# A change to a kernel

A Trainium2 kernel in raw Bass. Each change is traced through the code before it is run; then its result is given, and at the end why.

## The inputs

From the reference program:

~~~python
D_MODEL = 2048
BATCH = 1
SEQ = 256
DEPTH = 1
MIX_WIDTH = D_MODEL
MLA_WIDTH = D_MODEL // 2
HGRN_WIDTH = MIX_WIDTH - MLA_WIDTH
MLA_HEADS = 8
MLA_V_DIM = MLA_WIDTH // MLA_HEADS
MLA_NOPE_DIM = 128
MLA_ROPE_DIM = 64
MLA_Q_RANK = D_MODEL // 4
MLA_KV_RANK = D_MODEL // 8
ROPE_BASE = 10000.0
Q_BLOCK = 128
HGRN_HEADS = 8
HGRN_KEY_DIM = 128
HGRN_VAL_DIM = HGRN_WIDTH // HGRN_HEADS
HGRN_QK_WIDTH = HGRN_HEADS * HGRN_KEY_DIM
HGRN_CHUNK = 64
D_FF = 4 * D_MODEL
NORM_EPS = 1e-6
N_MOD = 6
IN_WIDTH = MLA_Q_RANK + MLA_KV_RANK + MLA_ROPE_DIM + 3 * HGRN_QK_WIDTH + 2 * HGRN_WIDTH
GRID_W = 64
WIN_R = 8
WIN_C = 16
ATTN_HEADS = 8
HEAD_DIM = 128
D_ATTN = ATTN_HEADS * HEAD_DIM
D_CONV = D_MODEL // 2
CONV_WIDTH = 31
CONV_PAD = CONV_WIDTH // 2
D_FF_2 = -(-8 * D_MODEL // (3 * 256)) * 256
EPS = 1e-6
IN_SPLITS = [D_ATTN, D_ATTN, D_ATTN, D_CONV, D_CONV, D_MODEL, D_MODEL]
N_IN = sum(IN_SPLITS)
_drawn_inputs = setup_inputs
def setup_inputs(seed=0):
    out = dict(first_inputs(seed))
    for name, value in second_inputs(seed + 1).items():
        if name != "x":
            out[name + "_2"] = value
    return out
def setup_inputs(seed=0):
    import zlib
    import numpy as np
    out = dict(_drawn_inputs(seed))
    spreads = {}
    factors = {'post_mix_g': 2.77,
     'pre_mlp_g': 2.831,
     'post_mlp_g': 2.819,
     'q_norm_g': 8.0,
     'kv_norm_g': 5.683,
     'hgrn_norm_g': 12.739,
     'hgrn_lb_logits_fwd': 3.093,
     'hgrn_lb_logits_bwd': 3.414,
     'rpb_2': 2.677,
     'conv_ln_b_2': 3.74,
     'b_dw_2': 2.782}
    for name, (base, spread) in spreads.items():
        noise = np.random.default_rng([zlib.crc32(name.encode()), seed]).standard_normal(out[name].shape)
        drawn = base * np.exp(spread * noise) if base else spread * noise
        out[name] = __import__('jax').numpy.asarray(drawn.astype(out[name].dtype))
    for name, factor in factors.items():
        out[name] = (out[name] * factor).astype(out[name].dtype)
    return out
~~~

## The kernel

This version passes the check below. Parts that the changes do not touch are left out, as marked.

~~~python
from contextlib import ExitStack
import numpy as np
import concourse.bass as bass
from concourse import mybir
F32 = mybir.dt.float32
F32R = mybir.dt.float32r
I32 = mybir.dt.int32
U8 = mybir.dt.uint8
ALU = mybir.AluOpType
ACT = mybir.ActivationFunctionType
AX = mybir.AxisListType
P = 128
T = 256
D = 2048
DT = D // P
# ... lines 16 to 19 left out
NW = 512
SLOTS = 4
MW = 1024
BLOCKS = D // NW
# ... lines 24 to 31 left out
N_MOD = 6
MLA_SCALE = 192 ** -0.5
NA_SCALE = 128 ** -0.5
GRID_W, WIN_C, WIN_R, GRID_ROWS = 64, 16, 8, 4
RPB_H, RPB_W = 2 * WIN_R - 1, 2 * WIN_C - 1
TAPS = 31
PAD = TAPS // 2
# ... lines 39 to 74 left out
        later, earlier = blocks[:, 1].ravel()[None], blocks[:, 0].ravel()[None]
# ... lines 76 to 126 left out
def build(nc, d, out):
    ctx = ExitStack()
    with ctx:
# ... lines 130 to 149 left out
        acts = place("acts", [P, DT, 2, T], F32R)
# ... lines 151 to 158 left out
        mods = place("mods", [P, N_MOD * DT], F32)
        gains = place("gains", [P, DT], F32)
        lb = place("lb", [P, 4, HEADS], F32)
        ring = place("ring", [P, 4, T], F32)
# ... lines 163 to 177 left out
        ps = ctx.enter_context(nc.psum_tensor("ps", [P, 8, 512], F32))
# ... lines 179 to 225 left out
        bias = place("bias", [P, 2, HEADS, GRID_ROWS, GRID_W], F32, big + 72 * size_tile)
# ... lines 227 to 304 left out
        scale_used, shift_used, gains_ready = sem("scale_used"), sem("shift_used"), sem("gains_ready")
# ... lines 306 to 310 left out
        mods_done = sem("mods_done")
# ... lines 312 to 351 left out
        def column(name, i=0, n=1):
            return cols[:, COLUMN[name] + i:COLUMN[name] + i + n]
# ... lines 354 to 369 left out
        class Split:
            def __init__(self, src, tiles, dst):
                self.src, self.tiles, self.dst = src, tiles, dst
                self.hi = count("split_hi", tiles // 2)
                self.lo = count("split_lo", tiles // 2)
        class Attention:
            def __init__(self, v, v_tok, prob, prob_t, dst, scale, bias=None, lag=1):
# ... lines 377 to 379 left out
                self.scale, self.bias = scale, bias
# ... lines 381 to 383 left out
                self.biased = count("att_biased", UNITS if bias is not None else 0)
# ... lines 385 to 388 left out
                self.turned = count("att_turned", UNITS)
                self.moved = count("att_moved", UNITS)
                self.out = count("att_out", HEADS)
                self.hi = count("att_hi", HEADS)
                self.lo = count("att_lo", HEADS)
        class Tokens:
            def __init__(self, y, row, gain=None, partial=False, row_landed=None, stream=True):
                self.y, self.row, self.gain, self.partial, self.stream = y, row, gain, partial, stream
                self.row_mm = count("row_mm", 1 if row_landed is None else 0)
                self.row_moved = count("row_moved", 4 if row_landed is None else 0)
                self.row_ready = self.row_moved(4) if row_landed is None else (row_landed, 16)
# ... lines 400 to 406 left out
                self.power = count("w_squared", 8 if stream else 0)
        class Turn:
            def __init__(self, xh, gain, shift=None, parked=None, halves=2):
                self.xh, self.gain, self.shift, self.parked = xh, gain, shift, parked
# ... lines 411 to 413 left out
                self.turned = count("xh_turned", DT)
                self.ring = count("h_ring", DT if shift else 0)
                self.hi = count("h_high", DT)
                self.lo = count("h_low", DT)
        row_3_landed, row_4_landed = sem("row_3_landed"), sem("row_4_landed")
        t_1 = Turn(xh_0, gains, (mods, 0), x_turned, 1)
        att1 = Attention(kv1[:, :, 1, :], v1_tok, prob1, prob1_t, att_out, MLA_SCALE, lag=2)
        o_1 = Tokens(y_1, row_1, gate_col, True)
        t_2 = Turn(xh_1, gains, (mods, 3 * DT))
        o_2 = Tokens(y_2, row_2, gate_col, True)
        t_3 = Turn(y_2, column("mix_pre_g_2", 0, DT))
        att2 = Attention(None, v2_tok, prob2, prob2_t, heads_2, NA_SCALE, bias, lag=2)
        s_conv = Split(zc, HEADS, acts[:, HEADS:2 * HEADS])
        s_merged = Split(gate2, DT, acts)
        o_3 = Tokens(y_3, row_3, row_landed=row_3_landed)
        t_4 = Turn(y_3, column("ffn_pre_g_2", 0, DT))
        o_4 = Tokens(y_4, row_4, row_landed=row_4_landed, stream=False)
        last_of = {"w_or": o_1, "down_1": o_2, "out_2": o_3, "down_2": o_4}
        by_tokens = {"w_oa": o_1, "w_or": o_1, "down_0": o_2, "down_1": o_2, "out_2": o_3, "down_2": o_4}
# ... lines 433 to 440 left out
        def added_at(o, half, quarter):
            return o.added(ADDED.index((half, quarter)) + 1 if o.stream else 4 * half + quarter + 1)
# ... lines 443 to 467 left out
        bias_rows = bias[:].rearrange("p s h i c -> p (s h i c)").rearrange("p (n w) -> p n w", w=512)
        block = ctx.enter_context(nc.Block())
        @block.sync
        def _(sp):
            sp.dma_start(consts[:, :], d["consts"]).then_inc(loads, 16)
            for dst, src in vector_loads(d, v_rows, early=True):
                sp.dma_start(dst, src).then_inc(loads, 16)
# ... lines 475 to 489 left out
            def chunk(ph, it, j, first):
# ... lines 491 to 493 left out
                if free is not None:
# ... lines 495 to 497 left out
                src = lin_.w[row:row + kn * P, bass.ds(panel * lin_.step + lin_.col0, lin_.width)]
                slot = j % SLOTS
                to = wide[0][:, slot, 0:kn, 0:lin_.width] if lin_.by_token else w_raw[:, slot, 0:kn, 0:lin_.width]
                sp.dma_start(to, src.rearrange("(k p) n -> p k n", p=P)).then_inc(landed[slot], 16)
            def side(ph, it, n, section, r, i):
# ... lines 503 to 505 left out
                elif n == 0:
                    sp.wait_ge(scale_used, BLOCKS * BLOCK_PIECES)
                    sp.wait_ge(shift_used, 2 * BLOCKS * BLOCK_PIECES)
# ... lines 509 to 512 left out
            for n in range((BLOCKS + 1) * BLOCK_PIECES + 2):
                if n < BLOCKS * BLOCK_PIECES:
# ... lines 515 to 534 left out
                half, quarter = divmod(g, 4)
                cut = slice(quarter * NW, (quarter + 1) * NW)
                sp.wait_ge(*o_4.added(g + 1))
                sp.dma_start(out[0, half * P:(half + 1) * P, cut], y_4[:, half, cut]).then_inc(out_stored, 16)
            sp.wait_ge(out_stored, 8 * 16)
        @block.gpsimd
        def _(pool):
            pool.dma_start(masks_i[:, :], d["masks"]).then_inc(late_loads, 16)
            for dst, src in vector_loads(d, v_rows, early=False):
# ... lines 544 to 549 stand in the diff
                for i in range(GRID_ROWS):
                    src = bass.AP(d["rpb_2"].tensor,
                                  (i - r + WIN_R - 1) * RPB_W + WIN_C - 1 - (GRID_W - 1),
                                  [[1, GRID_W], [RPB_H * RPB_W, HEADS], [1, GRID_W]])
                    rows = slice((r % 2) * GRID_W, (r % 2 + 1) * GRID_W)
                    pair = r * GRID_ROWS + i
                    pool.wait_ge(chunk_used, chunk_seq(by_name["in_c"], pair // 4, 2 * (pair % 4)) + 1)
                    pool.dma_start(bias[rows, r // 2, :, i, :], src).then_inc(bias_landed, 16)
            pool.wait_ge(ln_norm, 2 * HEADS)
# ... lines 559 to 562 left out
        def _(pe):
# ... lines 564 to 593 left out
            def token_chunk(ph, j, halves=(0, 1)):
# ... lines 595 to 599 left out
                for k in range(kn):
                    at_first, at_last = j == ids[0] and k == 0, j == ids[-1] and k == kn - 1
                    hi, lo = (wide[i][:, slot, k, 0:lin_.width] for i in (1, 2))
                    for half in halves:
                        o = ps[:, bank + half, 0:lin_.width]
                        a_hi, a_lo = (lin_.act[:, k0 + k, i, half * P:(half + 1) * P] for i in range(2))
                        pe.matmul(o, a_hi, hi, start=at_first, stop=False, skip_group_check=True)
                        pe.matmul(o, a_hi, lo, start=False, stop=False, skip_group_check=True)
                        mm = pe.matmul(o, a_lo, hi, start=False, stop=at_last, skip_group_check=True)
# ... lines 609 to 612 left out
            def token_panel(ph, b):
                lin_ = ph.body[b][0]
                seq = panel_seq(ph, 0, b)
                if ph.name == "in_v":
                    pe.wait_ge(mods_done, BLOCKS)
# ... lines 618 to 623 left out
                for j in ids[:len(ids) - len(by_half)]:
                    if b == 0 and ph.name in ready:
                        pe.wait_ge(*ready[ph.name](sum(ph.chunks[j][1:])))
                    token_chunk(ph, j)
                    beside(ph, j, True)
                for half in range(2):
                    for j in by_half:
                        token_chunk(ph, j, (half,))
# ... lines 632 to 638 stand in the diff
                        mm = pe.transpose(ps[:, 4 + k // 2 % 4, c:c + P], t.xh[:, half, k * P:(k + 1) * P], ident)
                    mm.then_inc(t.turned.sem, 1)
            def turn_first(t):
                for k in range(4):
                    pe.wait_ge(*t.scaled(1))
                    pe.transpose(ps[:, 4 + k // 2 % 4, k % 2 * T:k % 2 * T + P], t.xh[:, 0, k * P:(k + 1) * P], ident)
            def spread_row(o):
                for k in range(DT):
                    mm = pe.matmul(ps[:, 4 + k // 4, (k % 4) * P:(k % 4 + 1) * P],
                                   o.gain[:, k:k + 1].to_broadcast([P, P]), ident, start=True, stop=True)
# ... lines 649 to 651 left out
            ready = {
                "uq": lambda k: (lat_lo, 6), "up_0": t_2.lo, "in_c": t_3.lo, "gate_up": t_4.lo,
                "w_oa": att1.lo, "w_or": lambda k: (h_lo, -(-k // 4)), "att_o": att2.lo,
                "conv_o": lambda k: s_conv.lo(k // 2), "out_2": lambda k: s_merged.lo(k // 2),
# ... lines 656 to 658 left out
            turns = {"up_0": t_2, "in_c": t_3, "gate_up": t_4}
# ... lines 660 to 664 left out
            def attention_step(a, scores, u):
                def pv(h):
                    pe.wait_ge(*a.moved(2 * h + 2))
                    if h >= 1:
                        pe.wait_ge(*a.lo(h))
# ... lines 670 to 678 left out
                if 0 <= v < UNITS:
# ... lines 680 to 685 left out
                    mm.then_inc(a.turned.sem, 1)
# ... lines 687 to 696 left out
            def beside(ph, j, first):
# ... lines 698 to 700 left out
                if ph.name == "in_f":
# ... lines 702 to 711 left out
                    if j in (31, 32):
                        pe.wait_ge(*att1.lo(HEADS))
# ... lines 714 to 720 left out
                if ph.name == "w_or" and j == 3:
                    pe.wait_ge(gate_ready, 1)
                    pe.wait_ge(h_out, 2)
                    spread_row(o_1)
# ... lines 725 to 738 left out
                if ph.name == "att_o" and 1 <= j <= 4:
                    for k in (2 * j - 2, 2 * j - 1):
                        pe.wait_ge(ln_sq, k + 1)
                        pe.matmul(ps[:, 5, 0:T], ones[:, :], ring[:, k % 4, :], start=k == 0,
# ... lines 743 to 765 left out
            def block_columns(block):
                pe.wait_ge(shift_used, 2 * BLOCK_PIECES * (block + 1))
                if block:
                    pe.wait_ge(mods_done, block)
# ... lines 770 to 778 left out
            def turn_x(half):
                for quarter in range(4):
# ... lines 781 to 787 left out
                    mm.then_inc(t_1.turned.sem, 2)
            def opening_chunk(block, c):
                ph, j = phases[0], 6 * block + c
                pe.wait_ge(*t_1.lo(ph.chunks[j][1] + 2))
# ... lines 792 to 830 left out
            def turn_latent():
                pe.wait_ge(summed, 3)
                pe.wait_ge(lat_scaled, 4)
                for k in range(7):
                    for half in range(2):
                        src = q_tok[:, half, k * P:(k + 1) * P] if k < 4 else \
# ... lines 837 to 853 left out
            def diagonal():
                pe.wait_ge(summed, summed_all("in_f"))
                pe.wait_ge(mods_done, 8)
# ... lines 857 to 926 left out
            def before_up_0():
# ... lines 928 to 932 left out
                pe.wait_ge(mods_done, 10)
# ... lines 934 to 943 left out
            def before_att_o():
                pe.wait_ge(conv_step, TAPS * HEADS)
                pe.wait_ge(*att2.lo(HEADS))
# ... lines 947 to 970 left out
        def _(act):
            def round_chunk(ph, it, j, first):
# ... lines 973 to 977 left out
                if free is not None:
                    act.wait_ge(chunk_used, free)
                if lin_.by_token:
                    act.copy(wide[1][:, slot, 0:kn, 0:lin_.width],
                             wide[0][:, slot, 0:kn, 0:lin_.width]).then_inc(hi_ready, 1)
                else:
                    act.copy(w_hi[:, slot, 0:kn, 0:lin_.width],
# ... lines 985 to 990 left out
            def evict(ph, it, b, first):
# ... lines 992 to 1000 left out
                act.copy(half_sum[:, pair, 0:n, :], ps[:, 2 * pair:2 * pair + n, T:2 * T]).then_inc(half_ready, 1)
# ... lines 1002 to 1006 left out
            def token_squares(ph, b):
# ... lines 1008 to 1010 left out
                if kind in ("tokens_raw", "tokens_part"):
# ... lines 1012 to 1015 left out
                    act.copy(o, ps[:, bank:bank + 2, 0:lin_.width]).then_inc(summed, 1)
# ... lines 1017 to 1025 left out
                for half in range(2):
                    if b or half:
                        act.wait_ge(*o.squared(2 * b + half))
                    if kind == "tokens":
                        if half == 1:
                            act.wait_ge(*o.weighed(b + 1))
                        src = ps[:, 2 * bank_pair(ph, b) + half, :]
                    else:
                        src = o.y[:, half, b * NW:(b + 1) * NW]
                    if o.stream and b >= 2 and half == 0 and o.partial:
                        act.wait_ge(*o.power(2 * (b - 1)))
                    if o.stream and b >= 1 and not o.partial:
                        act.wait_ge(*o.power(2 * (b - 1) + half))
                    act.activation(square, src, ACT.Square,
# ... lines 1040 to 1045 left out
            def weighed_square(o, b, half, after=None):
                last = b == D // NW - 1
                act.wait_ge(*o.squared(after if after is not None else 2 * b + 4 if o.partial else 2 * b + 3 + half))
                if 2 * b + half:
                    act.wait_ge(*o.power(2 * b + half))
                if o.partial:
                    act.wait_ge(*o.weighed(4 + half if last else b + 1))
                    src = y_last(o, half) if last else o.y[:, half, b * NW:(b + 1) * NW]
                else:
                    act.wait_ge(*weighed_at(o, b, half))
                    src = o.y[:, half, b * NW:(b + 1) * NW]
                act.activation(square, src, ACT.Square, scale=D ** -0.5,
                               accum_out=parts[:, half, 1, b:b + 1]).then_inc(o.power.sem, 1)
# ... lines 1059 to 1068 left out
            def latent_scale():
                act.wait_ge(lat_stat, 4)
                for b, (tok, rank) in enumerate(((q_tok, Q_RANK), (kv_tok, KV_RANK))):
                    for half in range(2):
                        act.activation(tok[:, half, 0:rank], tok[:, half, 0:rank], ACT.Identity,
                                       scale=lat_root[:, b, half:half + 1]).then_inc(lat_scaled, 1)
            def latent_high():
                act.wait_ge(lat_turned, 1)
                for k in LATENT_ORDER:
                    src = ps[:, k % 4, k // 4 * T:(k // 4 + 1) * T]
                    if k == 6:
                        act.copy(kr[ROPE:P, :], src[ROPE:P]).then_inc(kr_moved, 1)
                    else:
                        act.activation(lat[:, k, 0, :], src, ACT.Identity, scale=latent_gain(k)).then_inc(lat_hi, 1)
            def keep_row(o):
                for i in range(4):
                    act.wait_ge(*o.row_mm(1))
                    act.copy(o.row[:, i * NW:(i + 1) * NW], ps[:, 4 + i, :]).then_inc(o.row_moved.sem, 1)
# ... lines 1087 to 1090 left out
            def turn_norm(t):
# ... lines 1092 to 1098 left out
                for i, half, cut in sorted(pieces(), key=lambda p: p[1]):
                    act.activation(t.xh[:, half, cut], x_tok[:, half, cut], ACT.Identity,
                                   scale=x_root[:, half:half + 1]).then_inc(t.scaled.sem, 1)
            def square_last(o, ph, half):
                b = ph.n_panels - 1
                act.wait_ge(*o.squared(2 * b + half))
                if o.stream:
                    act.wait_ge(*o.power(7 if half else 5))
                if o.partial:
# ... lines 1108 to 1111 left out
                    src = o.y[:, half, b * NW:(b + 1) * NW]
                else:
# ... lines 1114 to 1116 left out
                        act.wait_ge(*o.first_half(1))
                    src = ps[:, 2 * bank_pair(ph, b) + half, :]
                act.activation(square, src, ACT.Square,
                               accum_out=y_sums[:, half, b:b + 1]).then_inc(o.squared.sem, 1)
            def scale_half(o, t, half, quarter):
                act.wait_ge(*t.stat(3 * half + 3))
                act.wait_ge(*added_at(o, half, quarter))
                cut = slice(quarter * NW, (quarter + 1) * NW)
                act.activation(t.xh[:, half, cut], x_tok[:, half, cut], ACT.Identity,
# ... lines 1126 to 1137 stand in the diff
                act.activation(ap, ap, ACT.Sqrt).then_inc(stat.sem, 1)
            def split_tiles(s, first, end):
                for k in range(first, end, 2):
                    act.copy(s.dst[:, k:k + 2, 0, :], s.src[:, k:k + 2, :]).then_inc(s.hi.sem, 1)
            def move_values(tok, turned, moved):
                flat = tok.rearrange("p s h d -> p (s h d)")
                for i in range(4):
                    act.wait_ge(*turned(4 * i + 4))
                    act.copy(flat[:, i * 512:(i + 1) * 512], ps[:, 4 + i, :]).then_inc(moved.sem, 1)
            def attention_step(a, u):
                if u < UNITS:
                    act.wait_ge(*a.maxed(2 * u + 2))
                    if u >= 2:
                        act.wait_ge(*a.turned(u - 1))
                    src = ps[:, 4 + u % 2, 0:T] if a.bias is None else a.prob[:, u % 2, :]
                    act.activation(a.prob[:, u % 2, :], src, ACT.Exp, bias=small[:, u, 1:2],
                                   scale=a.scale if a.bias is None else 1.0,
                                   accum_out=small[:, u, 2:3]).then_inc(a.exped.sem, 1)
                if 2 <= u < UNITS + 2:
                    v = u - 2
                    h, half = divmod(v, 2)
                    act.wait_ge(*a.turned(v + 1))
                    if h >= 2:
                        act.wait_ge(*a.out(h - 1))
                    act.copy(a.prob_t[:, h % 2, :, half * P:(half + 1) * P],
                             ps[:, 6, 0:T].rearrange("p (s q) -> p s q", s=2)).then_inc(a.moved.sem, 1)
                if u >= 4 and u % 2 == 0 and (u - 4) // 2 < HEADS:
                    h = (u - 4) // 2
                    act.wait_ge(*a.out(h + 1))
                    act.copy(a.dst[:, h, 0, :], ps[:, 7, 0:T]).then_inc(a.hi.sem, 1)
            def beside(ph, it, j, first):
# ... lines 1169 to 1181 left out
                if ph.name == "w_or":
                    if j == 6:
                        keep_row(o_1)
# ... lines 1185 to 1190 left out
                if ph.name == "att_o":
                    if 2 <= j <= 5:
                        for k in (2 * j - 4, 2 * j - 3):
# ... lines 1194 to 1196 left out
                            act.activation(ring[:, k % 4, :], zc[:, k, :], ACT.Square).then_inc(ln_sq, 1)
# ... lines 1198 to 1201 left out
                    if j in (12, 13):
                        for k in range(4 * j - 48, 4 * j - 44):
                            act.wait_ge(ln_norm, k + 1)
                            act.activation(cb[:, k, :], zc[:, k, :], ACT.Sigmoid,
                                           bias=column("conv_ln_b_2", k)).then_inc(ln_sig, 1)
# ... lines 1207 to 1214 left out
            def move_vectors(tiles):
                for t in tiles:
                    rows = min(P, N_COLUMNS - t * P)
                    act.wait_ge(cols_turned, tiles[-1] + 1)
                    act.copy(cols[:, t * P:t * P + rows],
                             ps[:, 4 + t // 4, (t % 4) * P:(t % 4) * P + rows]).then_inc(cols_moved, 1)
            def start():
                move_vectors([0])
                act.wait_ge(cols_moved, 1)
                act.activation(silu_c[:, 0:DT], column("c", 0, DT), ACT.Sigmoid).then_inc(c_sig, 1)
# ... lines 1225 to 1227 left out
                for half in range(2):
                    for quarter in range(4):
                        act.wait_ge(*t_1.turned(8 * half + 2 * quarter + 2))
                        act.copy(x_turned[:, 4 * quarter:4 * quarter + 4, half * P:(half + 1) * P],
# ... lines 1232 to 1235 left out
                for block in range(1, BLOCKS + 1):
# ... lines 1237 to 1239 left out
                    act.copy(scale_row, ps[0:1, 6, :]).then_inc(row_out, 1)
                    act.wait_ge(gains_ready, block)
                    for k in range(4 * block - 4, 4 * block):
                        act.activation(acts[:, k, 0, :], x_turned[:, k, :], ACT.Identity, scale=gains[:, k:k + 1],
                                       bias=mods[:, k:k + 1]).then_inc(t_1.hi.sem, 1)
# ... lines 1245 to 1249 left out
            def forget_step(j):
# ... lines 1251 to 1259 left out
                if j in (34, 35, 38, 39):
# ... lines 1261 to 1264 left out
                    for h in range(4 * quad, 4 * quad + 4):
                        act.activation(f[:, h, :], f[:, h, :], ACT.Identity, scale=lb[:, 2 * i + 1, h:h + 1],
                                       bias=lb[:, 2 * i, h:h + 1]).then_inc(f_done, 1)
            def hgrn_step(g):
                if g == 4:
                    flat = a_diag[:].rearrange("p h s t -> p (h s t)")
                    act.wait_ge(diag_mm, 16)
                    for i in range(4):
                        act.copy(flat[:, i * 512:(i + 1) * 512], ps[:, 4 + i, :]).then_inc(diag_moved, 1)
                if g == 22:
                    flat = a_off[:].rearrange("p s h t -> p (s h t)")
                    for i in range(4):
                        act.wait_ge(off_mm, 4 * i + 4)
                        act.copy(flat[:, i * 512:(i + 1) * 512], ps[:, 4 + i, :]).then_inc(off_moved, 1)
                    act.wait_ge(summed, summed_all("in_hg"))
                    act.activation(hb[:, :, :], hg[:, :, :], ACT.Sigmoid).then_inc(hg_sig, 1)
                if g == 24:
                    flat = qb[:].rearrange("p h t -> p (h t)")
                    squared = kf[:].rearrange("p h t -> p (h t)")
                    for i in range(4):
                        cut = slice(i * 512, (i + 1) * 512)
                        act.wait_ge(ho_mm, 2 * i + 2)
                        act.copy(flat[:, cut], ps[:, 4 + i, :]).then_inc(ho_moved, 1)
# ... lines 1288 to 1291 left out
                if g == 29:
                    for i in range(2):
                        heads = slice(4 * i, 4 * i + 4)
                        act.wait_ge(h_out, 2 * i + 2)
                        act.copy(acts[:, HEADS + 4 * i:HEADS + 4 * i + 4, 0, :], qb[:, heads, :]).then_inc(h_hi, 1)
# ... lines 1297 to 1344 left out
        def _(dve):
            count = [0]
            def link(ins):
                ins.then_inc(dve_chain, 1)
                count[0] += 1
                dve.wait_ge(dve_chain, count[0])
            def remainder(ph, it, j):
# ... lines 1352 to 1356 left out
                dve.tensor_tensor(low[cut], raw[cut], high[cut].bitcast(F32), ALU.subtract).then_inc(lo_ready, 1)
# ... lines 1358 to 1410 left out
            def modulation(ph, it, first, n, section, r, i):
# ... lines 1412 to 1416 left out
                if first and r == 0:
                    ins = dve.tensor_scalar(acc, mod_w[:, slot, :], c, None, ALU.mult)
                else:
                    dve.wait_ge(side_products, piece_seq(ph, it, n) - 1)
                    ins = dve.scalar_tensor_tensor(acc, mod_w[:, slot, :], c, acc, ALU.mult, ALU.add)
                ins.then_inc(side_products, 1)
            def convolution(tile, n, done):
                tap = (PAD, *range(PAD), *range(PAD + 1, TAPS))[n]
                shift = tap - PAD
                to, end = max(0, -shift), min(T, T - shift)
                w = cols[:, bass.ds(tile + (COLUMN["w_dw_2"] + tap * HEADS), 1)]
                z_ = z[:, bass.ds(tile, 1), to + shift:end + shift]
                o = zc[:, bass.ds(tile, 1), to:end]
                if n == 0:
                    ins = dve.tensor_scalar(o, z_, w, cols[:, bass.ds(tile + COLUMN["b_dw_2"], 1)],
                                            ALU.mult, ALU.add)
                else:
                    dve.wait_ge(conv_step, done)
                    ins = dve.scalar_tensor_tensor(o, z_, w, o, ALU.mult, ALU.add)
                ins.then_inc(conv_step, 1)
            def evict(ph, it, b, first):
# ... lines 1438 to 1468 left out
                else:
# ... lines 1470 to 1475 left out
                    hi = lin_.out[:, tiles, 0, :]
                    dve.tensor_scalar(hi, tmp, 1.0, None, ALU.mult).then_inc(extra, 1)
                    dve.wait_ge(extra, ex + 2)
                    dve.tensor_tensor(lin_.out[:, tiles, 1, :], tmp, hi.bitcast(F32), ALU.subtract).then_inc(extra, 1)
            def token_evict(ph, b):
# ... lines 1481 to 1488 left out
                if kind == "tokens_add":
                    dve.tensor_tensor(o.y[:, :, cut], o.y[:, :, cut], ps[:, bank:bank + 2, :],
                                      ALU.add).then_inc(summed, 1)
                    if b and o is not o_1:
# ... lines 1493 to 1516 left out
            def cross(o, b, half):
                last = b == D // NW - 1
                if o is o_1 and b == 0 and half == 0:
# ... lines 1520 to 1530 left out
            def stream_root(o, t, half):
                r = y_root[:, half:half + 1]
                dve.wait_ge(*o.crossed(7 + half))
                dve.wait_ge(*o.power(7 + half))
                link(dve.tensor_reduce(whole[:, half, :], parts[:, half, :, :], AX.X, ALU.add))
                link(dve.tensor_scalar(whole[:, half, 1:2], whole[:, half, 1:2], r, whole[:, half, 0:1],
                                       ALU.mult, ALU.add))
                link(dve.tensor_scalar(mean_x[:, half:half + 1], whole[:, half, 1:2], r, mean_x[:, half:half + 1],
# ... lines 1539 to 1541 left out
            def inverse_root(sums, ap, stat, squared):
                dve.wait_ge(*squared(8))
                link(dve.tensor_reduce(mean_x[:, :], sums[:, :, :], AX.X, ALU.add))
                link(dve.tensor_scalar(mean_x[:, :], mean_x[:, :], 1.0 / D, None, ALU.mult))
                dve.tensor_scalar(ap, mean_x[:, :], EPS, None, ALU.add).then_inc(stat.sem, 1)
                invert_root(ap, stat)
            def half_root(sums, ap, stat, half):
                link(dve.tensor_reduce(ap[:, half:half + 1], sums[:, half, :], AX.X, ALU.add))
# ... lines 1550 to 1555 left out
            def add_last(o, ph, half):
                b = ph.n_panels - 1
                if o.partial:
# ... lines 1559 to 1563 left out
                    ins = dve.tensor_tensor(y, y, ps[:, 2 * bank_pair(ph, b) + half, :], ALU.add)
                    ins.then_inc(*((summed, 1) if half else (o.half_added.sem, 1)))
            def weigh_last(o, ph, half):
# ... lines 1567 to 1574 left out
                else:
                    ins = dve.tensor_tensor(y, ps[:, 2 * bank_pair(ph, b) + half, :], row, ALU.mult)
                    ins.then_inc(*((summed, 1) if half else (o.weighed.sem, 1)))
# ... lines 1578 to 1582 left out
                for quarter in quarters:
                    cut = slice(quarter * NW, (quarter + 1) * NW)
                    y = y_last(o, half) if o.partial and quarter == 3 else o.y[:, half, cut]
                    dve.scalar_tensor_tensor(to[:, half, cut], y, y_root[:, half:half + 1],
                                             x_tok[:, half, cut], ALU.mult, ALU.add).then_inc(o.added.sem, 1)
            def turn_low(o, t, before, ph):
                for k in range(DT + 2):
                    if k in (2, 6):
                        residual(o, before, x_tok, 0, [2 + k // 4])
# ... lines 1592 to 1615 stand in the diff
                if o.partial:
                    weigh(o, 2)
                    cross(o, 2, 0)
                add_last(o, before, 0)
                if o.partial:
                    weigh_last(o, before, 0)
                    cross(o, 2, 1)
                dve.wait_ge(*o.squared(7))
                half_root(y_sums, y_root, o.stat, 0)
# ... lines 1625 to 1666 left out
                                      ALU.add).then_inc(lat_stat, 1)
                dve.wait_ge(lat_stat, 3)
                dve.reciprocal(lat_root[:, :, :], lat_root[:, :, :]).then_inc(lat_stat, 1)
            def latent_low():
                dve.wait_ge(kr_moved, 1)
                for k, rounded in LATENT_ROUNDED.items():
                    dve.wait_ge(lat_hi, rounded)
                    dve.scalar_tensor_tensor(lat[:, k, 1, :], ps[:, k % 4, k // 4 * T:(k // 4 + 1) * T], latent_gain(k),
# ... lines 1675 to 1682 stand in the diff
            def split_tiles(s, first, end):
                for k in range(first, end, 2):
                    dve.wait_ge(*s.hi(k // 2 + 1))
                    dve.tensor_tensor(s.dst[:, k:k + 2, 1, :], s.src[:, k:k + 2, :],
                                      s.dst[:, k:k + 2, 0, :].bitcast(F32), ALU.subtract).then_inc(s.lo.sem, 1)
            def attention_step(a, u):
                if u < UNITS:
                    dve.wait_ge(*a.scores(u + 1))
                    src = ps[:, 4 + u % 2, 0:T]
                    if a.bias is not None:
                        if u >= 2:
                            dve.wait_ge(*a.turned(u - 1))
                        h, half = divmod(u, 2)
                        dve.scalar_tensor_tensor(
                            a.prob[:, u % 2, :], src, a.scale,
                            a.bias[:, half, h, :, :].rearrange("p i c -> p (i c)"),
                            ALU.mult, ALU.add).then_inc(a.biased.sem, 1)
                        dve.wait_ge(*a.biased(u + 1))
                        src = a.prob[:, u % 2, :]
                    dve.tensor_reduce(small[:, u, 0:1], src, AX.X, ALU.max).then_inc(a.maxed.sem, 1)
                    dve.wait_ge(*a.maxed(2 * u + 1))
                    dve.tensor_scalar(small[:, u, 1:2], small[:, u, 0:1],
                                      -(a.scale if a.bias is None else 1.0), None,
# ... lines 1706 to 1713 left out
                if u >= 4 and u % 2 == 0 and (u - 4) // 2 < HEADS:
                    h = (u - 4) // 2
                    dve.wait_ge(*a.hi(h + 1))
                    dve.tensor_tensor(a.dst[:, h, 1, :], ps[:, 7, 0:T], a.dst[:, h, 0, :].bitcast(F32),
                                      ALU.subtract).then_inc(a.lo.sem, 1)
# ... lines 1719 to 1725 left out
            def layer_norm_step(j):
# ... lines 1727 to 1731 left out
                if 1 <= j <= 4:
                    for k in (2 * j - 2, 2 * j - 1):
                        dve.tensor_tensor(zc[:, k, :], zc[:, k, :], mean[:, :], ALU.subtract).then_inc(ln_center, 1)
# ... lines 1735 to 1740 left out
                if 10 <= j <= 11:
                    for k in range(4 * j - 40, 4 * j - 36):
                        dve.scalar_tensor_tensor(zc[:, k, :], zc[:, k, :], column("conv_ln_g_2", k), rstd[:, :],
                                                 ALU.mult, ALU.mult).then_inc(ln_norm, 1)
                if j in (13, 14):
                    for k in range(4 * j - 52, 4 * j - 48):
                        dve.wait_ge(ln_sig, k + 1)
                        dve.wait_ge(ln_norm, k + 1)
                        dve.scalar_tensor_tensor(zc[:, k, :], zc[:, k, :], column("conv_ln_b_2", k), cb[:, k, :],
# ... lines 1750 to 1753 left out
            def take_mods(groups, before, bank=4):
                dve.wait_ge(mod_mm, before + groups)
                at_ = 8 * before
                dve.tensor_tensor(mods[:, at_:at_ + 8 * groups], ps[:, bank, 0:8 * groups],
                                  column("b_mod", at_, 8 * groups), ALU.add).then_inc(mods_done, groups)
                dve.wait_ge(mods_done, before + groups)
            def start():
# ... lines 1761 to 1763 left out
                dve.tensor_tensor(silu_c[:, DT:2 * DT], silu_c[:, 0:DT], column("c", 0, DT),
                                  ALU.mult).then_inc(c_silu, 1)
                dve.wait_ge(c_silu, 1)
                for block in range(BLOCKS + 1):
# ... lines 1768 to 1770 left out
                    for p in range(BLOCK_PIECES):
                        if block < BLOCKS:
# ... lines 1773 to 1779 left out
                        if block == 0 and p == 6:
                            dve.wait_ge(late_loads, 16 * N_LATE)
                            link(dve.tensor_copy(masks[:].rearrange("p a l t -> p (a l t)"), masks_i[:, :]))
            def shift_piece(block, p):
# ... lines 1784 to 1789 left out
                for k in range(2):
                    w, c = tile[:, slot, k * NW:(k + 1) * NW], silu_c[:, DT + 2 * p + k:DT + 2 * p + k + 1]
                    if p == 0 and k == 0:
                        ins = dve.tensor_scalar(acc, w, c, None, ALU.mult)
                    else:
                        dve.wait_ge(shift_used, 2 * n + k)
                        ins = dve.scalar_tensor_tensor(acc, w, c, acc, ALU.mult, ALU.add)
                    ins.then_inc(shift_used, 1)
            def take_block(block):
                k = slice(4 * block, 4 * block + 4)
                dve.wait_ge(mod_mm, block + 1)
                link(dve.tensor_tensor(mods[:, DT + 4 * block:DT + 4 * block + 4], ps[:, 7, 0:4],
                                       column("b_mod", DT + 4 * block, 4), ALU.add))
                dve.tensor_tensor(mods[:, k], ps[:, 7, 4:8], column("b_mod", 4 * block, 4),
                                  ALU.add).then_inc(mods_done, 1)
                dve.wait_ge(mods_done, block + 1)
                dve.scalar_tensor_tensor(gains[:, k], mods[:, DT + 4 * block:DT + 4 * block + 4], 1.0,
                                         column("pre_mix_g", 4 * block, 4), ALU.add, ALU.mult).then_inc(gains_ready, 1)
                dve.wait_ge(gains_ready, block + 1)
            def apply_block(block):
# ... lines 1810 to 1812 left out
                else:
                    dve.wait_ge(*t_1.lo(4 * block))
                for k in tiles:
                    dve.tensor_scalar(ring[:, k % 4, :], x_turned[:, k, :], gains[:, k:k + 1], mods[:, k:k + 1],
                                      ALU.mult, ALU.add).then_inc(t_1.ring.sem, 1)
                for k in tiles:
                    dve.wait_ge(*t_1.ring(k + 1))
                    dve.wait_ge(*t_1.hi(k + 1))
                    dve.tensor_tensor(acts[:, k, 1, :], ring[:, k % 4, :], acts[:, k, 0, :].bitcast(F32),
                                      ALU.subtract).then_inc(t_1.lo.sem, 1)
            def forget_step(j):
                if j == 29:
                    for i, name in enumerate(("hgrn_lb_logits_fwd", "hgrn_lb_logits_bwd")):
                        dve.tensor_tensor(lb[:, 2 * i, :], column(name, 0, HEADS), column(name, HEADS, HEADS),
                                          ALU.subtract).then_inc(lb_diff, 1)
# ... lines 1828 to 1842 left out
            def hgrn_step(g):
# ... lines 1844 to 1872 left out
                if g in (30, 31):
# ... lines 1874 to 1876 left out
                    dve.tensor_tensor(acts[:, tiles, 1, :], qb[:, 4 * i:4 * i + 4, :],
                                      acts[:, tiles, 0, :].bitcast(F32), ALU.subtract).then_inc(h_lo, 1)
# ... lines 1879 to 1926 left out
            def rope(i):
# ... lines 1928 to 1933 left out
                turned = ps[r, 4 + i % 4, 0:n * T].rearrange("p (h t) -> p h t", t=T)
                sin, cos = (cos_sin[r, k:k + 1, :].to_broadcast([ROPE, n, T]) for k in (1, 0))
                dve.tensor_tensor(rot[r, 0:n, :], turned, sin, ALU.mult).then_inc(rot_done, 1)
# ... lines 1937 to 1965 left out
def follow_stream(eng, phases, split, evict, hooks, beside, opening=None, boundary=None, boundaries=()):
    def run(ph, it, first, before, after):
        for b in range(len(ph.body)):
            ids = chunk_ids(ph, b)
            turned = first and b == 0 and ph.name in boundaries
# ... lines 1971 to 1994 left out
    before = None
    for ph, after in zip(phases, [*phases[1:], None]):
# ... lines 1997 to 2001 left out
        before = (ph, ph.iters - 1, last, ph.iters == 1)
def chunk_ids(ph, b):
    return [j for j, (bb, _, _) in enumerate(ph.chunks) if bb == b]
def vector_loads(d, v_rows, early):
    for name, rows in VECTORS:
        src = d[name].rearrange("a (r p) -> (a r) p", p=P) if name != "w_dw_2" else \
# ... lines 2008 to 2036 left out
~~~

## The check

Each version is built for the chip and then run in the instruction-level simulator with its race detector on. The run must end, and the outputs must be finite and agree with the reference within bounds. A version can fail by a data race, a semaphore race, a deadlock, NaN or inf, wrong values, a read of memory that it has not written, or a refusal by the build. The simulator fills memory that was never written with NaN and refuses most reads of bytes that still belong to an earlier tile.

## Change 1, to the kernel above

~~~diff
--- before.py
+++ after.py
@@ -544,6 +544,15 @@
                 pool.dma_start(dst, src).then_inc(late_loads, 16)
             pool.dma_start(pos_i[ROPE:P, :],
                            d["positions"][0:1, :].to_broadcast([ROPE, T])).then_inc(pos_landed, 16)
+            tile, c0 = t_2.shift
+            pool.wait_ge(mods_done, 10)
+            pool.wait_ge(*o_1.power(8))
+            for k in range(DT):
+                if k >= 4:
+                    pool.wait_ge(*t_2.lo(k - 3))
+                pool.wait_ge(*t_2.hi(k + 1))
+                pool.tensor_scalar(ring[:, k % 4, :], acts[:, k, 0, :].bitcast(F32), tile[:, c0 + k:c0 + k + 1], None,
+                                   ALU.subtract).then_inc(t_2.ring.sem, 1)
             pool.wait_ge(summed, summed_all("down_1"))
             pool.wait_ge(*t_3.turned(DT))
             for r in range(GRID_ROWS):
@@ -632,7 +641,7 @@
             def turn(t, tiles):
                 for k in tiles:
                     if k >= 8 and k % 2 == 0:
-                        pe.wait_ge(*(t.ring if t.shift else t.lo)(k - 6))
+                        pe.wait_ge(*t.lo(k - 6))
                     pe.wait_ge(*t.scaled(2 * (k // 4) + 2))
                     for half in (range(2) if k >= 4 else (1,)):
                         c = k % 2 * T + half * P
@@ -1126,12 +1135,19 @@
                                scale=x_root[:, half:half + 1]).then_inc(t.scaled.sem, 1)
             def turn_high(t, tiles):
                 for k in tiles:
+                    src = ps[:, 4 + k // 2 % 4, k % 2 * T:(k % 2 + 1) * T]
+                    act.wait_ge(*t.turned((k | 1) + 1))
                     if t.shift is not None:
-                        act.wait_ge(*t.ring(k + 1))
-                        act.copy(acts[:, k, 0, :], ring[:, k % 4, :]).then_inc(t.hi.sem, 1)
+                        tile, c0 = t.shift
+                        if k in (2, 6):
+                            act.wait_ge(*added_at(o_1, k // 4, 2))
+                        if k == 0:
+                            act.wait_ge(mods_done, 10)
+                            act.wait_ge(gains_ready, BLOCKS + 1)
+                        act.activation(acts[:, k, 0, :], src, ACT.Identity, scale=t.gain[:, k:k + 1],
+                                       bias=tile[:, c0 + k:c0 + k + 1]).then_inc(t.hi.sem, 1)
                     else:
-                        act.wait_ge(*t.turned((k | 1) + 1))
-                        act.activation(acts[:, k, 0, :], ps[:, 4 + k // 2 % 4, k % 2 * T:(k % 2 + 1) * T], ACT.Identity,
+                        act.activation(acts[:, k, 0, :], src, ACT.Identity,
                                        scale=t.gain[:, k:k + 1]).then_inc(t.hi.sem, 1)
             def root(ap, stat, half=0):
                 act.wait_ge(*stat(3 * half + 1))
@@ -1592,24 +1608,17 @@
                         residual(o, before, x_tok, 1, [2 + k // 4])
                     if k in (6, 10, 14):
                         remainder(ph, 0, k // 4)
-                    if t.shift is not None and k < DT:
-                        tile, c0 = t.shift
-                        if k >= 4:
-                            dve.wait_ge(*t.lo(k - 3))
-                        dve.wait_ge(*t.turned((k | 1) + 1))
-                        src = ps[:, 4 + k // 2 % 4, k % 2 * T:(k % 2 + 1) * T]
-                        dve.tensor_scalar(ring[:, k % 4, :], src, t.gain[:, k:k + 1],
-                                          tile[:, c0 + k:c0 + k + 1], ALU.mult, ALU.add).then_inc(t.ring.sem, 1)
                     if k >= 2:
                         n = k - 2
-                        dve.wait_ge(*t.hi(n + 1 if t.shift else (n | 1) + 1))
-                        hi = acts[:, n, 0, :].bitcast(F32)
+                        src = ps[:, 4 + n // 2 % 4, n % 2 * T:(n % 2 + 1) * T]
                         if t.shift is not None:
-                            ins = dve.tensor_tensor(acts[:, n, 1, :], ring[:, n % 4, :], hi, ALU.subtract)
+                            dve.wait_ge(*t.ring(n + 1))
+                            less = ring[:, n % 4, :]
                         else:
-                            src = ps[:, 4 + n // 2 % 4, n % 2 * T:(n % 2 + 1) * T]
-                            ins = dve.scalar_tensor_tensor(acts[:, n, 1, :], src,
-                                                           t.gain[:, n:n + 1], hi, ALU.mult, ALU.subtract)
+                            dve.wait_ge(*t.hi((n | 1) + 1))
+                            less = acts[:, n, 0, :].bitcast(F32)
+                        ins = dve.scalar_tensor_tensor(acts[:, n, 1, :], src, t.gain[:, n:n + 1], less,
+                                                       ALU.mult, ALU.subtract)
                         ins.then_inc(t.lo.sem, 1)
                 dve.wait_ge(*t.lo(DT))
             def boundary(o, t, before, ph):
@@ -1675,8 +1684,9 @@
                                              lat[:, k, 0, :].bitcast(F32), ALU.mult,
                                              ALU.subtract).then_inc(lat_lo, 1)
             def scale_gain(name, scale):
-                link(dve.scalar_tensor_tensor(gains[:, :], mods[:, scale * DT:(scale + 1) * DT], 1.0,
-                                              column(name, 0, DT), ALU.add, ALU.mult))
+                dve.scalar_tensor_tensor(gains[:, :], mods[:, scale * DT:(scale + 1) * DT], 1.0,
+                                         column(name, 0, DT), ALU.add, ALU.mult).then_inc(gains_ready, 1)
+                dve.wait_ge(gains_ready, BLOCKS + 1)
             def gate_gain(name, gate):
                 dve.tensor_tensor(gate_col[:, :], mods[:, gate * DT:(gate + 1) * DT],
                                   column(name, 0, DT), ALU.mult).then_inc(gate_ready, 1)
~~~

### Trace

1. The hunks, in order.
- GpSimd: a new loop of 16 `tensor_scalar` ops reads `acts[:, k, 0, :]` and `mods` column `c0 + k` (c0 = 48) and writes `ring[:, k % 4, :]`. It waits on `mods_done`, `o_1.power`, `t_2.lo` and `t_2.hi`, and increments `t_2.ring`.
- PE `turn`: the wait before reusing a bank becomes `t.lo(k - 6)` for every Turn.
- ACT `turn_high`: with a shift it now reads PSUM bank `4 + k // 2 % 4`, with `gains` as scale and `mods` as bias. New waits are on `turned`, `o_1.added`, `mods_done` and `gains_ready`.
- DVE `turn_low`: the ring producer goes. The low part reads PSUM and `ring[:, n % 4]` after `t.ring(n + 1)`.
- DVE `scale_gain`: `link` is replaced by an increment of `gains_ready` and a wait for 5.

2. Arithmetic and operands. The ring slot holds hi − shift, so low = src·gain − (hi − shift) = (src·gain + shift) − hi, which is the old quantity up to fp32 rounding. The GpSimd op names `ring`, `acts` and `mods`, all in SBUF, with `ring` F32 and the input bitcast to F32. The DVE op has one PSUM tensor input, `src`. The ACT form with pointer scale and bias into `acts[:, k, 0, :]` is an SBUF write and a PSUM read, both allowed to ScalarE. The `mods` columns are 48 to 63, inside 96.

3. The bank map for `t_2`. Tile k sits in bank `4 + k // 2 % 4`, columns `k % 2 * T` onward, on all 128 partitions.
- k = 0, 1: bank 4, columns 0:256 and 256:512.
- k = 2, 3: bank 5. k = 6, 7: bank 7.
- k = 8, 9: bank 4 again. k = 14, 15: bank 7.

Each even/odd pair shares one 2 KiB bank. Before the change, DVE alone read these banks on the shift path, since ACT copied from `ring`. Now ACT and DVE both read them.

4. Can DVE's read of tile n overlap ACT's read of tile n + 1 in the same bank?
- n = 0: DVE waits `t.ring(1)`. GpSimd raises it after `pool.wait_ge(*t_2.hi(k + 1))` with k = 0, which is `hi(1)`. That orders DVE after ACT's tile 0 only.
- ACT's tile 1 reads bank 4, columns 256:512, after `turned(2)`, the same wait as tile 0. It has no wait on `ring` or `lo`.
- DVE then reads bank 4, columns 0:256. No semaphore chain ties this to the completion of ACT's tile 1, which would be `hi(2)`.
- The unshifted path closes exactly this with `dve.wait_ge(*t.hi((n | 1) + 1))`: `hi(2)` for n = 0. The shift path now waits on neither `hi((n | 1) + 1)` nor `ring((n | 1) + 1)`.
- The Trainium skill, "PSUM — Partial Sum Buffer", states that two engines on the same bank and quadrant at once collide, reads against reads included, even at disjoint columns.

5. Do other waits in DVE's stream close it indirectly?
- For n = 0 (loop k = 2) DVE first issues `residual(o, before, x_tok, 0, [2])`. Its printed lines carry no wait on `hi`. Lines 1578 to 1582 are left out.
- The new `act.wait_ge(*added_at(o_1, k // 4, 2))` at k = 2 and 6 orders ACT after DVE's residual adds. That is the opposite direction, and it precedes tiles 2 and 6, not 1.
- Middle trip n = 8: DVE waits `ring(9)`, which implies `hi(9)`. ACT's tile 9 gives `hi(10)` and reads bank 4. DVE's own order adds only `ring(8)`, which is lower.
- n = 12 (loop k = 14): `remainder(ph, 0, 3)` runs first, and its waits are left out. The trips n = 2, 6, 10 and 14 have no `remainder` in front.
- n = 14 (loop k = 16): no call precedes the wait. `ring(15)` implies `hi(15)` and, through GpSimd's wait, `lo(11)`. ACT's tile 15 reads bank 7 and gives `hi(16)`, unordered with DVE's read.
- Odd n is safe: n = 15 waits `ring(16)`, which implies `hi(16)`.

The latency of the GpSimd op may usually let ACT finish first, but no semaphore guarantees it. The even trips leave a bank conflict that nothing orders.

6. PE reuse of banks. At k = 8 PE waits `lo(2)`: DVE has finished tiles 0 and 1. `lo(2)` follows `ring(2)`, which follows `hi(2)`, so ACT's reads of bank 4 are also complete. At k = 14 the wait is `lo(8)`, which covers tiles 6 and 7 of bank 7. ACT's `turned((k | 1) + 1)` covers both writes of a pair. These accesses are ordered.

7. Ring slots. GpSimd at k = 4 overwrites slot 0 after `lo(1)`. At k = 15 it overwrites slot 3 after `lo(12)`, the read of tile 11. For k = 0 to 3, the earlier users include `apply_block` and any alias such as `square`. The placement is left out. The wait `o_1.power(8)` covers the last `weighed_square`. Consecutive GpSimd ops read no bytes that another GpSimd op wrote.

8. Is there a cycle?
- ACT tile 2 waits for the add of (half 0, quarter 2). DVE issues it at loop k = 2, before its wait on `ring(1)`.
- ACT tile 6 waits for (half 1, quarter 2). The hunk context shows `residual(o, before, x_tok, 1, [2 + k // 4])`, and its condition is left out. If it came later than loop k = 8, `ring(7)` would block. The index gives quarter 2 only for k below 4, so it is issued early.
- GpSimd's wait `power(8)` depends on where ACT issues the last `weighed_square`, which is not printed.
- The later GpSimd waits (`down_1`, `t_3.turned`) come after `t_2` finishes.

The printed lines show no cycle.

9. `gains_ready`. `take_block` gives 4 increments, each followed by DVE's own wait. `scale_gain` gives the fifth and waits for 5. ACT's wait for 5 orders its read of `gains`. The call sites of `scale_gain` are left out. `t_3` and `t_4` take their gains from `column(...)`, so `t_2` is the only other user of `gains`. `mods_done` at 10 is the value PE uses in `before_up_0`. Dropping `link` lowers `count[0]` and `dve_chain` together.

10. Writes to `acts[:, k, 0, :]`. ACT formerly waited on DVE through `ring(k + 1)`, which carried all earlier DVE progress. The new `added_at` waits replace part of that order. Whether they cover every buffer that aliases `acts` rests on placements that are left out, so this stays a possible second race.

11. Weighing. The values are right, the operands are legal, and no deadlock shows. The fault of steps 4 and 5 exists on every schedule as a missing order: for even n, DVE reads a PSUM bank after `ring(n + 1)` while ACT's read of tile n + 1 in the same bank is unordered with it. It should be met first at bank 4, tiles 0 and 1 of `t_2`, and at the latest at tiles 14 and 15. The possible alias race of step 10 is of the same class. The forecast is a data race reported as a PSUM bank conflict.

Verdict before the run: it fails with a data race (chance of passing: 17 in 100).

### Result

The version failed with a data race.

~~~text
PsumBankConflict: PSUM bank conflict (core 0): DVE READ(ps) and the earlier Activation READ(ps) both use PSUM bank 4, partitions 0-31, and nothing orders them: the earlier instruction is Activation instruction #368 and engine DVE is only synchronized with Activation instructions through #367.
Prior Instruction I-13186 : ACT Activation wait:S[xh_turned]>=18 out=[dt.float32r@acts_53_set+512:[[8192, 128], [1, 256]]] in=[dt.float32@ps_set+2304:[[4096, 128], [1, 256]], dt.float32@mods_60_set+49:[[96, 128], [1, 1]], dt.float32@gains_61_set+1:[[16, 128], [1, 1]], 0] func=ActivationFunctionType.Identity  update:S[h_high]++1
Current Instruction I-16793 : DVE TensorScalarPtr wait:S[h_ring]>=17 out=[dt.float32r@acts_53_set+256:[[8192, 128], [1, 256]]] in=[dt.float32@ps_set+2048:[[4096, 128], [1, 256]], dt.float32@gains_61_set:[[16, 128], [1, 1]], dt.float32@ring_63_set:[[1024, 128], [1, 256]]] op0=AluOpType.mult reverse0=False op1=AluOpType.subtract reverse1=False apply_transpose=False is_tensor_scalar_addr=False is_scalar_tensor_tensor=True is_tensor_tensor_scan=False negate_second_output=False  update:S[h_low]++1
~~~

## Trying a fix

Steps 4 and 5 found this. ACT instruction #368 reads `ps_set+2304`, tile 1 of `t_2` in bank 4; DVE reads `ps_set+2048`, tile 0, after `h_ring` 17, which covers ACT only through #367. DVE needs the odd tile's ring count, which implies `hi`.

~~~diff
--- before.py
+++ after.py
@@ -1613,5 +1613,5 @@
                         src = ps[:, 4 + n // 2 % 4, n % 2 * T:(n % 2 + 1) * T]
                         if t.shift is not None:
-                            dve.wait_ge(*t.ring(n + 1))
+                            dve.wait_ge(*t.ring((n | 1) + 1))
                             less = ring[:, n % 4, :]
                         else:
~~~

`ring((n | 1) + 1)` follows `hi((n | 1) + 1)`, so both ACT reads of a bank precede DVE's. GpSimd's odd tile needs at most `lo(n - 2)`, already given, so the four slots suffice. The remaining risk is a hidden race in the new order: ACT's writes to `acts` against buffers that may alias it, or the first use of `ring` by GpSimd. The first `acts` writes raised no complaint, which favours a pass. Chance of passing: 77 in 100.

The patched version passed the check.

The run confirms the added order and shows no race or deadlock behind it; the patched version was not run on a chip. The patch cures the fault: before each even tile DVE waits for both of ACT's reads of the bank. It also waits for GpSimd's operation on the odd tile, slightly more order than needed, and gives up that overlap. The change otherwise stands.

## Why change 1 failed

The deciding rule comes from the Trainium skill, "PSUM — Partial Sum Buffer": a read by one engine and a read by another collide on a shared bank and quadrant. Before the change ACT copied from `ring` on the shift path, so DVE alone read these banks there. A chip would be harmed wherever the two reads overlap, with a collision error and wrong data; whether GpSimd's latency hides the overlap is not run.

The trace in hindsight. Step 4 decided it, and its pair is the one reported.

One unsupported statement and one false one:
- Step 5, n = 8: "DVE's own order adds only `ring(8)`". That trip is loop k = 10, where `remainder(ph, 0, 2)` runs first, with its lines left out. Loop k = 6 (n = 4) has one too, and a wait passed inside such a call holds for the later trips too, so the closing claim about the even trips, repeated in step 11, is shown for n = 0 and 2 but not from n = 4 on, the claim for n = 14 included.
- Step 8: "its condition is left out". The half 1 `residual` stands under the printed `if k in (2, 6):`, so quarter 2 is issued at k = 2.

Steps 7 to 10 rested partly on left-out lines. The result settles that `residual` adds no order after `hi(2)` before tile 0's read. The patched version keeps the lines of step 10, and the simulator reports no alias race or cycle there.

To carry over. When a change makes a second engine read PSUM tiles that are packed two to a bank, check that each of its reads is ordered, before or after, against every access of the other engine to that bank and quadrant, not only against those to its own tile. Follow a wait relayed through a third engine back to the exact count it implies.
